# A change to a kernel

A Trainium2 kernel in Tile. Each change is traced through the code before it is run; then its result is given, and at the end why.

## The inputs

From the reference program:

~~~python
D_MODEL = 1024
BATCH = 1
SEQ = 512
DEPTH = 2
GRID_W = 64
CTX_LEN = 256
CONV_DIM = D_MODEL // 2
CONV_K = 31
D_INNER = D_MODEL
SSM_HEAD_DIM = 64
N_SSM_HEADS = D_INNER // SSM_HEAD_DIM
SSM_GROUPS = 4
D_STATE = 128
SSM_CONV_K = 5
CHUNK = 128
NORM_GROUP = D_INNER // SSM_GROUPS
D_XBC = D_INNER + 2 * SSM_GROUPS * D_STATE
D_MIX = CONV_DIM + D_INNER
D_PROJ = 2 * CONV_DIM + D_INNER + D_XBC + N_SSM_HEADS
D_FF = 4 * D_MODEL
DEEPNORM_ALPHA = (2 * DEPTH) ** 0.25
DEEPNORM_BETA = (8 * DEPTH) ** -0.25
LN_EPS = 1e-5
RMS_EPS = 1e-5
kernel_name = "hybrid_conformer_ssd_diffusion_block"
F32 = jnp.float32
_drawn_inputs = setup_inputs
def setup_inputs(seed: int = 0) -> dict:
    key = jax.random.key(seed)
    ks = jax.random.split(key, 26)
    def nrm(k, shape, s):
        return s * jax.random.normal(k, shape, F32)
    H = N_SSM_HEADS
    dt0 = jnp.exp(jax.random.uniform(ks[13], (DEPTH, 2, H), F32, math.log(1e-3), math.log(1e-1)))
    return {
        'x': nrm(ks[0], (BATCH, SEQ, D_MODEL), 1.0),
        'c': nrm(ks[1], (BATCH, D_MODEL), 1.0),
        'ctx': nrm(ks[2], (BATCH, CTX_LEN, D_MODEL), 1.0),
        'c_ctx': nrm(ks[3], (D_MODEL,), 1.0),
        'w_mod': nrm(ks[4], (DEPTH, D_MODEL, 6 * D_MODEL), D_MODEL ** -0.5),
        'b_mod': nrm(ks[5], (DEPTH, 6 * D_MODEL), 0.01),
        'w_in': nrm(ks[6], (DEPTH, D_MODEL, D_PROJ), D_MODEL ** -0.5),
        'conv_w': nrm(ks[7], (DEPTH, CONV_K, CONV_DIM), CONV_K ** -0.5),
        'conv_b': nrm(ks[8], (DEPTH, CONV_DIM), 0.01),
        'conv_ln_g': 1.0 + nrm(ks[9], (DEPTH, CONV_DIM), 0.01),
        'conv_ln_b': nrm(ks[10], (DEPTH, CONV_DIM), 0.01),
        'ssm_conv_w': nrm(ks[11], (DEPTH, SSM_CONV_K, D_XBC), SSM_CONV_K ** -0.5),
        'ssm_conv_b': nrm(ks[12], (DEPTH, D_XBC), 0.01),
        'dt_bias': dt0 + jnp.log(-jnp.expm1(-dt0)),
        'a_log': jnp.log(jax.random.uniform(ks[14], (DEPTH, 2, H), F32, 1.0, 16.0)),
        'd_skip': 1.0 + nrm(ks[15], (DEPTH, 2, H), 0.01),
        'ssm_norm_w': 1.0 + nrm(ks[16], (DEPTH, D_INNER), 0.01),
        'w_out': nrm(ks[17], (DEPTH, D_MIX, D_MODEL), DEEPNORM_BETA * D_MIX ** -0.5),
        'ln1_g': 1.0 + nrm(ks[18], (DEPTH, D_MODEL), 0.01),
        'ln1_b': nrm(ks[19], (DEPTH, D_MODEL), 0.01),
        'w1': nrm(ks[20], (DEPTH, D_MODEL, D_FF), D_MODEL ** -0.5),
        'w2': nrm(ks[21], (DEPTH, D_FF, D_MODEL), DEEPNORM_BETA * D_FF ** -0.5),
        'ln2_g': 1.0 + nrm(ks[22], (DEPTH, D_MODEL), 0.01),
        'ln2_b': nrm(ks[23], (DEPTH, D_MODEL), 0.01),
    }
def setup_inputs(seed=0):
    import zlib
    import numpy as np
    out = dict(_drawn_inputs(seed))
    spreads = {}
    factors = {'ctx': 5.425,
     'c_ctx': 4.271,
     'b_mod': 4.125,
     'conv_b': 8.0,
     'conv_ln_g': 200.0,
     'conv_ln_b': 200.0,
     'ssm_conv_b': 8.0,
     'd_skip': 200.0,
     'ssm_norm_w': 127.381,
     'ln1_g': 12.414,
     'ln1_b': 12.652,
     'ln2_g': 35.902,
     'ln2_b': 36.001}
    for name, (base, spread) in spreads.items():
        noise = np.random.default_rng([zlib.crc32(name.encode()), seed]).standard_normal(out[name].shape)
        drawn = base * np.exp(spread * noise) if base else spread * noise
        out[name] = __import__('jax').numpy.asarray(drawn.astype(out[name].dtype))
    for name, factor in factors.items():
        out[name] = (out[name] * factor).astype(out[name].dtype)
    return out
~~~

## The kernel

This version passes the check below. Parts that the changes do not touch are left out, as marked.

~~~python
from collections import deque
import concourse.bass as bass
import concourse.tile as tile
from concourse import mybir
from concourse._compat import with_exitstack
F32 = mybir.dt.float32
F32R = mybir.dt.float32r
I32 = mybir.dt.int32
AF = mybir.ActivationFunctionType
ALU = mybir.AluOpType
PSUM = bass.MemoryType.PSUM
DRAM = bass.MemoryType.DRAM
DM = 1024
NL = 512
NCX = 256
GRID = 64
KCONV = 31
ALPHA = 4.0 ** 0.25
EPS = 1e-5
DEPTH = 2
CW, CLG, CLB, SW, SB, CB, NW, L1G, L1B, L2G, L2B = 0, 124, 128, 132, 212, 228, 232, 240, 248, 256, 264
MB = 272
NPV = 288
HALVED = 228
GZB, XBB, YB, EB, TB, FXB, FBB, XDB, B0B, RAWB = 4, 6, 4, 3, 2, 2, 3, 2, 2, 2
BGR = 4
SQV = (1, 2, 3)
TAILV = 1
BGP = 100
GSUB = 1
DSUB = "SS"
ZLATE = (0, 1, 2, 3)
CNS = ('aa', 'aa')
CNFRONT = 0
CNP = 100
FOLD = 1
FILLO = 0
FILLM = 4
SIDE = 5
FILL = (2, 4)
LOOK = (2, 2)
GO = 3
GC = 2
BGF = (0, 0)
FSPL = (0, 0, 512, 1024)
FSTEP = 512
FORD = 1
FG = 0
SWB = 3
DTK = (5, 7)
UAT = 2
PAT = 8
SPR = 100
H0F = 1
MLAG = (0, 3)
MPRI = 0
LRES = 5
RB = 5
LATE = (0, 0, 0, 0, 0)
RGATE = 9
RBEG = 6
XSIL = ((), ())
ZSIL = ((), ())
XPO = ()
WPRI = -100
CRP = 100
OPAIRS = ((4, 6, 0, 2, 8, 10), (4, 6, 8, 0, 2, 10))
SEQF = ["s0d0", "s1d1", "o0s2", "o1d2", "r0s3", "s4d3", "t0o2d4", "o3d5", "r1o4", "o5t1", "r2", "t2"]
SEQL = ["s0", "s1d2", "s2", "s3d3", "s4", "o2d4", "o3d5", "r1o4", "o5t1", "r2", "t2"]
@with_exitstack
def block(ctx, tc, a):
    nc = tc.nc
    V, S, G, T, Q = nc.vector, nc.scalar, nc.gpsimd, nc.tensor, nc.sync
    MUL, ADD, SUB = ALU.mult, ALU.add, ALU.subtract
    const = ctx.enter_context(tc.tile_pool(name="const", bufs=1))
    small = ctx.enter_context(tc.tile_pool(name="small", bufs=2))
    rawp = ctx.enter_context(tc.tile_pool(name="rawp", bufs=RAWB))
    splp = ctx.enter_context(tc.tile_pool(name="splp", bufs=3))
    hp = ctx.enter_context(tc.tile_pool(name="hp", bufs=1))
    cap = ctx.enter_context(tc.tile_pool(name="cap", bufs=1))
    dr = ctx.enter_context(tc.tile_pool(name="dr", bufs=1, space=DRAM))
    psA = ctx.enter_context(tc.tile_pool(name="psA", bufs=4, space=PSUM))
    psB = ctx.enter_context(tc.tile_pool(name="psB", bufs=3, space=PSUM))
    psM = ctx.enter_context(tc.tile_pool(name="psM", bufs=1, space=PSUM))
    def pa():
        return psA.tile([128, 512], F32, tag="A", name="pa")
    CNB = [{"a": pa, "b": lambda: pb(), "m": lambda: psM.tile([128, 512], F32, tag="M", name="pc")}[x] for x in "".join(CNS)]
    def pb():
        return psB.tile([128, 512], F32, tag="B", name="pb")
    cst = const.tile([128, 656], F32, name="cst")
    ident, triU, triL, ones, mean_m = (cst[:, i * 128:(i + 1) * 128] for i in range(5))
    sel = cst[:, 640:656]
    pv = const.tile([128, DEPTH, NPV], F32, name="pv")
    pr = const.tile([128, DEPTH, 3, 32], F32, name="pr")
    cst2 = const.tile([128, 8, 32], F32, name="cst2")
    modT = const.tile([128, DEPTH, 3, 2, 16], F32, name="modT")
    dsum = const.tile([128, DEPTH, 16], F32, name="dsum")
    wdt = const.tile([128, DEPTH, 8, 32], F32, name="wdt")
    nhalf = const.tile([128, 8], F32, name="nhalf")
    G.memset(nhalf, -0.5)
    cc = const.tile([128, 8, 2], F32, name="cc")
    Q.dma_start(cc, a["cc"])
    cth = const.tile([128, 8, 2], F32, name="cth")
    S.activation(cth, cc, AF.Tanh, scale=0.5)
    V.memset(cst2, 0.0)
    V.scalar_tensor_tensor(cth, cth, 1.0, cc, op0=ADD, op1=MUL)
    V.tensor_scalar(cst2[:, :, 0:2], cth, 0.5, None, op0=MUL)
    def parameters():
        Q.dma_start(cst[:, 0:640], a["consts"][:, 0:640])
        Q.dma_start(pr, a["pr"][None].to_broadcast([128, DEPTH, 3, 32]))
        V.tensor_scalar(pv[:, :, 0:HALVED], pv[:, :, 0:HALVED], 0.5, None, op0=MUL)
        S.activation(pr[:, :, 1, :], pr[:, :, 1, :], AF.Exp)
        V.tensor_scalar(pr[:, :, 1, :], pr[:, :, 1, :], -1.0, None, op0=MUL)
        V.tensor_tensor(dsum, pr[:, :, 2, 0:16], pr[:, :, 2, 16:32], op=ADD)
    grow = dr.tile([DEPTH, 2, 2, DM], F32, name="grow")
    mod_ps = {}
    def mod_load(l, part, kt):
        c0 = part * 2048
        raw = splp.tile([128, 2048], F32, tag="spl", name="mraw")
        Q.dma_start(raw, a["w_mod"][l, kt * 128:(kt + 1) * 128, c0:c0 + 2048])
        return raw
    def mod_step(l, part, kt, raw=None):
# ... lines 123 to 125 left out
        if kt == 0:
            mod_ps[l, part] = psM.tile([128, 512], F32, tag="M", name="pm")
        ps = mod_ps[l, part]
# ... lines 129 to 133 left out
        ms = small.tile([128, 512], F32, tag="misc", name="ms")
        bias = small.tile([128, 512], F32, tag="misc", name="bias")
# ... lines 136 to 139 left out
        V.tensor_tensor(ms, ps, bias, op=ADD)
        tp = pb()
        for q in range(4):
            T.transpose(tp[:, q * 128:(q + 1) * 128], ms[:, q * 128:(q + 1) * 128], ident)
# ... lines 144 to 155 left out
    def later(lag, fn, group=None):
        side.append((clock["t"] + lag, fn, group))
    def tick(mod_ok=True):
        clock["t"] += 1
        n = 2 if len(side) > SIDE else 1
        while n and side and side[0][0] <= clock["t"]:
            side.popleft()[1]()
            n -= 1
        if bg:
            p = tc.cur_priority
            tc.cur_priority = p + BGP
            for _ in range(clock["bg"]):
                if bg:
                    bg.popleft()()
            tc.cur_priority = p
        if mod_wait and mod_wait[0][0] <= clock["t"]:
            mod_step(*mod_wait.popleft()[1])
        if mod_ok and fill and clock["t"] % clock["fill"] == 0:
            f = fill.popleft()
            lag = MLAG[state["x"] is not None]
            if lag:
                mod_wait.append((clock["t"] + lag, (*f, ahead(MPRI, mod_load, *f))))
            else:
                mod_step(*f)
    def mod_rest():
        while mod_wait:
            mod_step(*mod_wait.popleft()[1])
        while fill:
            mod_step(*fill.popleft())
    def flush(group=None):
        while bg and group is None:
            bg.popleft()()
        while side and (group is None or any(x[2] == group for x in side)):
            side.popleft()[1]()
    def modvec(l, which, r, lng, lnb):
        sh = modT[:, l, 0, r, 0:8] if which == 0 else modT[:, l, 1, r, 8:16]
        sc = modT[:, l, 0, r, 8:16] if which == 0 else modT[:, l, 2, r, 0:8]
        A = small.tile([128, 8], F32, tag="mvA", name="mvA", bufs=4)
        B = small.tile([128, 8], F32, tag="mvB", name="mvB", bufs=4)
# ... lines 195 to 201 left out
        nB = small.tile([128, 8], F32, tag="mvN", name="mvN", bufs=4)
        V.tensor_scalar(nB, B, -1.0, None, op0=MUL)
        return A, B, nB
    def ahead(n, fn, *args):
        p = tc.cur_priority
        tc.cur_priority = p - n
        r = fn(*args)
        tc.cur_priority = p
        return r
# ... lines 211 to 228 left out
    def sub_engine(u, i):
        if u[0] in ("in", "z"):
            return G if i % GSUB == 0 else V
        if u[0] == "out":
            return G if plan.index(u) % GO == 0 and not ostate["late"] else V
        return V
    ostate = {"late": True, "n": 0}
    def emit_unit():
        i = state["next"]
        u = plan[i]
        if u[0] == "out" and state["hid"] is not None and i % 2:
            raw = state["hid"].tile([128, 1024], F32, tag="raw", name="raw", bufs=2)
        else:
            raw = rawp.tile([128, 1024], F32, tag="raw", name="raw")
# ... lines 243 to 245 left out
        Q.dma_start(dst, unit_src(u))
        if u[0] == "w2" and u[1] == DEPTH - 1 and u[2] == 7 and FOLD:
            g = state["gate"][:, None, u[3] * 512:(u[3] + 1) * 512].to_broadcast([128, 2, 512])
            (G if FOLD == 1 else V).tensor_tensor(dst, dst, g, op=MUL)
        state["n"] += 1
        if state["x"] is not None and state["n"] % 4 == 0:
            s = state["x"].tile([128, 2, 1024], F32R, tag="splx", name="splx")
        else:
            s = splp.tile([128, 2, 1024], F32R, tag="spl", name="spl")
# ... lines 255 to 258 left out
    def weight(u, look=None):
        if look is None:
            look = LOOK[state["x"] is not None]
        i = state["used"]
        assert plan[i] == u, (plan[i], u)
        while state["next"] < min(len(plan), i + 1 + look):
            ahead(WPRI, emit_unit)
        state["used"] += 1
        return ready.pop(i)
    PASSES = ((0, 0), (0, 1), (1, 0))
    def rsqrt(v, n, tag):
        y = small.tile([128, max(n, 2)], F32, tag=tag + "y", name="rsy")[:, 0:n]
        G.tensor_tensor(y, v, nhalf[:, 0:n], op=ALU.pow)
        return y
    def split_h(Hd, kt, t0, n, src, A, B, tmp, E=V, j=None, nB=None):
        j = kt if j is None else j
        hi = Hd[:, kt, 0, t0:t0 + n]
        S.activation(hi, src, AF.Identity, bias=B[:, j:j + 1], scale=A[:, j:j + 1])
        if nB is None:
            V.tensor_scalar(tmp, src, A[:, j:j + 1], B[:, j:j + 1], op0=MUL, op1=ADD)
            E.tensor_tensor(Hd[:, kt, 1, t0:t0 + n], tmp, hi.bitcast(F32), op=SUB)
        else:
            S.activation(tmp, hi.bitcast(F32), AF.Identity, bias=nB[:, j:j + 1])
            V.scalar_tensor_tensor(Hd[:, kt, 1, t0:t0 + n], src, A[:, j:j + 1], tmp, op0=MUL, op1=SUB)
    def col_matmul(ps, n, w, H):
        for kt in range(8):
            for i, (x, y) in enumerate(PASSES):
                T.matmul(ps[:, :n], lhsT=w[:, x, kt * 128:(kt + 1) * 128], rhs=H[:, kt, y, :],
                         start=(kt == 0 and i == 0), stop=(kt == 7 and i == 2))
    ccat = dr.tile([8, 128, NCX], F32, name="ccat")
    NT = NCX + NL
    NCH = NT // 128
    def dt_products(l, ps, n, H, half=None):
        for i in range(4) if half is None else (2 * half, 2 * half + 1):
            for j in range(4):
                kt = 4 * (i // 2) + j
                T.matmul(ps[32 * j:32 * j + 32, :n], lhsT=wdt[:, l, kt], rhs=H[:, kt, i % 2, :].bitcast(F32),
                         start=(i == 0), stop=(i == 3), tile_position=(0, 32 * j))
    def mixer(l, full, Hc, Hl, m1, m2, head=None):
        c_out = 0 if full else 2
        n_lo = 0 if full else NCX
        segs = ([(Hc, 0, NCX)] if full else []) + [(Hl, NCX, NL)]
        both = [(Hc, 0, NCX), (Hl, NCX, NL)]
        h4 = "p (h e) -> p h e"
        catc = cap.tile([128, 4 * NT + 8 * NL], F32, tag="CA", name="cat")
        conf_acc = catc[:, 0:4 * NT].rearrange("p (m t) -> p m t", m=4)
        cat_y = catc[:, 4 * NT:].rearrange("p (k t) -> p k t", k=8)
        def st(nm):
            return small.tile([128, 2, NCH, 16], F32, tag="d_" + nm, name="d_" + nm, bufs=1)
        D = {}
        def dt_unit():
            w = NCH * 16
            dtT = m2.tile([128, NT], F32, tag="t", name="dtT", bufs=TB)
            for q, (H, t0, n) in enumerate(both):
                if head is not None:
                    ps = head["dt"][q]
                else:
                    ps = pa()
                    dt_products(l, ps, n, H)
                S.copy(dtT[:, t0:t0 + n], ps[:, :n])
            def heads():
                tp = pb()
                for c in range(NCH):
                    T.matmul(tp[:, c * 16:(c + 1) * 16], lhsT=dtT[:, c * 128:(c + 1) * 128], rhs=sel, start=True,
# ... lines 323 to 338 left out
                V.scalar_tensor_tensor(x, x, 0.0, ln, op0=ALU.max, op1=ADD)
                dt = st("dt")
                V.tensor_tensor(dt, x, e, op=SUB)
                qs = st("qs")
                S.activation(qs, dt, AF.Ln)
                for d in range(2):
                    V.tensor_tensor(u[:, d], dt[:, d],
                                    pr[:, l, 1, None, 16 * d:16 * d + 16].to_broadcast([128, NCH, 16]), op=MUL)
                D.update(dt=dt, qs=qs, dA=u)
            def sums():
                dA = D["dA"]
                cps = pb()
                T.matmul(cps[:, 0:w], lhsT=triU, rhs=dA[:, 0].rearrange("p c h -> p (c h)"), start=True, stop=True)
                T.matmul(cps[:, w:2 * w], lhsT=triL, rhs=dA[:, 1].rearrange("p c h -> p (c h)"), start=True, stop=True)
# ... lines 353 to 364 left out
                for c in range(NCH):
                    S.activation(cdec[:, 1, (1 if c < 2 else 7) - c], tov[:, 1, c], AF.Exp)
                V.tensor_tensor(dte, dte, D["dt"], op=MUL)
                ecs = st("ecs")
                S.activation(ecs, cs, AF.Exp)
                D.update(cs=cs, dte=dte, cdec=cdec, ecs=ecs)
            def rows():
                scr = dr.tile([2, 16, NT], F32, name=f"cs_{l}")
                for d in range(2):
                    cT = m2.tile([128, NT], F32, tag="t", name="cT", bufs=TB)
                    for c0, c1 in ((0, 3), (3, 6)):
                        tp = pb()
                        for c in range(c0, c1):
                            T.transpose(tp[0:16, (c - c0) * 128:(c - c0 + 1) * 128], D["cs"][:, d, c, :], ident)
                        S.copy(cT[0:16, c0 * 128:c1 * 128], tp[0:16, 0:(c1 - c0) * 128])
                    Q.dma_start(scr[d], cT[0:16, :])
                D["scr"] = scr
            heads()
            sums()
            rows()
            tick()
        R = 12 if full else 8
        vps = []
        for _ in range(2):
            vp = m1.tile([128, R, GRID + KCONV - 1], F32, tag="vp", name="vp", bufs=2)
            G.memset(vp, 0.0)
            vps.append(vp)
        accs = [conf_acc[:, m, n_lo:NT] for m in range(4)]
        def conf(m, done=None):
            done_ = m == 0 and head is not None
            if done_:
                pA = head["A"]
            else:
                wA = weight(("in", l, m))
                pA = []
                for H, t0, n in segs:
                    ps = pa()
                    col_matmul(ps, n, wA, H)
                    pA.append(ps)
                tick()
                wG = weight(("in", l, 4 + m))
            t = m2.tile([128, NT], F32, tag="t", name="t", bufs=TB)
            for q, (H, t0, n) in enumerate(segs):
                if done_:
                    ps = head["G"][q]
                else:
                    ps = pa()
                    col_matmul(ps, n, wG, H)
                S.activation(t[:, t0:t0 + n], ps[:, :n], AF.Tanh, scale=0.5)
            while len(bg) > KCONV:
                bg.popleft()()
            vp = vps[m % 2]
            if full:
                for r in range(4):
                    lo, hi = max(0, 64 * r - 15), min(NCX, 64 * r + 79)
                    V.scalar_tensor_tensor(vp[:, r, 15 + lo - 64 * r:15 + hi - 64 * r], t[:, lo:hi], 1.0,
                                           pA[0][:, lo:hi], op0=ADD, op1=MUL)
            V.scalar_tensor_tensor(vp[:, R - 8:, 15:15 + GRID], t[:, NCX:].rearrange("p (r w) -> p r w", w=GRID), 1.0,
                                   pA[-1].rearrange("p (r w) -> p r w", w=GRID), op0=ADD, op1=MUL)
            cw = pv[:, l, CW + m * KCONV:CW + (m + 1) * KCONV]
            o = accs[m].rearrange("p (r w) -> p r w", w=GRID)
            run = {"o": o}
            def tap(j):
                if j == 0:
                    if not full:
                        pc = psM.tile([128, 512], F32, tag="M", name="pc")
                        run["o"] = pc.rearrange("p (r w) -> p r w", w=GRID)
                    V.tensor_scalar(run["o"], vp[:, :, 0:GRID], cw[:, 0:1], pv[:, l, CB + m:CB + m + 1], op0=MUL,
                                    op1=ADD)
                else:
                    V.scalar_tensor_tensor(o if j == KCONV - 1 else run["o"], vp[:, :, j:j + GRID], cw[:, j:j + 1],
                                           run["o"], op0=MUL, op1=ADD)
            for j in range(KCONV):
                bg.append(lambda j=j: tap(j))
            if done is not None:
                bg.append(done)
            tick()
        def conf_norm():
            X = {}
            spans = ([(0, NCX)] if full else []) + [(NCX, NL)]
            ch = range(c_out, NCH)
            def centre():
                for t0, n in spans:
                    ps = CNB[2 * l]()
                    for m in range(4):
                        T.matmul(ps[:, :n], lhsT=mean_m, rhs=conf_acc[:, m, t0:t0 + n], start=(m == 0), stop=(m == 3))
                    for m in range(4):
                        V.tensor_tensor(conf_acc[:, m, t0:t0 + n], conf_acc[:, m, t0:t0 + n], ps[:, :n], op=SUB)
            def variance():
                pv_ = CNB[2 * l + 1]()
                for m in range(4):
                    sq = m2.tile([128, NT], F32, tag="t", name="sq", bufs=TB)
# ... lines 457 to 460 left out
                var = small.tile([128, NCH], F32, tag="cvar", name="cvar", bufs=1)
                if not full:
                    V.memset(var, 1.0)
                V.tensor_reduce(var[:, c_out:],
# ... lines 465 to 468 left out
            def apply():
                prs = []
                for t0, n in spans:
                    ps = CNB[2 * l]()
                    for c in range(t0 // 128, (t0 + n) // 128):
                        o = c * 128 - t0
                        T.matmul(ps[:, o:o + 128], lhsT=X["y"][:, c:c + 1].to_broadcast([128, 128]), rhs=ident,
                                 start=True, stop=True)
                    prs.append((ps, t0, n))
                for m in range(4):
                    for ps, t0, n in prs:
# ... lines 480 to 482 left out
                    t = m2.tile([128, NT], F32, tag="t", name="t", bufs=TB)
# ... lines 484 to 487 left out
                def low(f):
                    p = tc.cur_priority
                    tc.cur_priority = p + CNP
                    f()
                    tc.cur_priority = p
# ... lines 493 to 499 left out
        def xbc_tile(kt, parts, f):
            wt = weight(("in", l, 8 + kt))
            w = pv[:, l, SW + kt * 5:SW + kt * 5 + 5]
            for H, t0, n in parts:
                ps = pa()
                col_matmul(ps, n, wt, H)
                S.activation(f[:, t0:t0 + n], ps[:, :n], AF.Identity, bias=pv[:, l, SB + kt:SB + kt + 1],
                             scale=w[:, 2:3])
# ... lines 508 to 513 left out
            t = m2.tile([128, NT], F32, tag="t", name="tm", bufs=TB)
# ... lines 515 to 517 left out
        def feat(tag, bufs):
            return m2.tile([128, NT], F32, tag=tag, name=tag, bufs=bufs)
        def prep(g, P):
            flush(("x", l, g - 1))
            xs = []
            for i in range(2):
                xs.append(xbc_tile(2 * g + i, both, m1.tile([128, NT], F32, tag="fx", name="fx", bufs=FXB)))
# ... lines 525 to 531 left out
            P["B"] = xbc_tile(8 + g, both, feat("fb", FBB))
            def xb_tiles(c):
                tp = pb()
                for i, s in enumerate((xs[0], xs[1], P["B"])):
                    T.transpose(tp[:, i * 128:(i + 1) * 128], s[:, c * 128:(c + 1) * 128], ident)
                xb = m2.tile([128, 384], F32, tag="xb", name="xb", bufs=XBB)
                S.copy(xb, tp[:, 0:384])
                P["XB"][c] = xb
# ... lines 540 to 543 left out
            P["C"] = xbc_tile(12 + g, segs, feat("fb", FBB))
            tick()
        def prep_z(g, P):
            w0 = weight(("z", l, g, 0))
            w1 = weight(("z", l, g, 1))
            for c2 in range(c_out // 2, 3):
                ps = pa()
                H, t0 = (Hc, 0) if c2 == 0 else (Hl, NCX)
                for cc_ in range(2):
                    o = (2 * c2 + cc_) * 128 - t0
                    for kt in range(8):
                        w = (w0, w1)[kt // 4]
                        k4 = kt % 4
                        for i, (x, y) in enumerate(PASSES):
                            T.matmul(ps[:, cc_ * 256:(cc_ + 1) * 256], lhsT=H[:, kt, y, o:o + 128],
                                     rhs=w[:, x, k4 * 256:(k4 + 1) * 256],
                                     start=(kt == 0 and i == 0), stop=(kt == 7 and i == 2))
                z = m2.tile([128, 512], F32, tag="gz", name="gz", bufs=GZB)
                S.activation(z, ps, AF.Tanh, scale=0.5)
                if g in ZSIL[l]:
                    zc = m2.tile([128, NT], F32, tag="t", name="zc", bufs=TB)
# ... lines 565 to 570 left out
        def put_y(kt, c2, src, w):
            if c2 == 0:
                t = m2.tile([128, NT], F32, tag="t", name="yst", bufs=TB)
                S.activation(t[:, 0:256], src, AF.Copy, scale=w)
                Q.dma_start(ccat[kt], t[:, 0:256])
            else:
                S.activation(cat_y[:, kt, (c2 - 1) * 256:c2 * 256], src, AF.Copy, scale=w)
        def ssd(g, P):
            hs = 4 * g
            E2 = V if g == 3 and TAILV else G
            X = dict(W=[None] * NCH, cbd=[None] * NCH, y=[None] * NCH, ss=[None] * 3)
            def rev(k):
                return (1 if k < 2 else 7) - k
            def states(k):
                if k == 0:
                    X["H"] = m2.tile([128, 5, 512], F32, tag="hst", name="hst", bufs=1)
                Hs = X["H"]
                cf, cb = k, rev(k)
                xd = m2.tile([128, 2, 256], F32, tag="xd", name="xd", bufs=XDB)
                for d, c in ((0, cf), (1, cb)):
                    G.tensor_tensor(xd[:, d].rearrange(h4, h=4), P["XB"][c][:, 0:256].rearrange(h4, h=4),
                                    D["dte"][:, d, c, hs:hs + 4, None].to_broadcast([128, 4, 64]), op=MUL)
                ps = pb()
                for d, c in ((0, cf), (1, cb)):
                    T.matmul(ps[:, d * 256:(d + 1) * 256], lhsT=P["XB"][c][:, 256:384], rhs=xd[:, d],
# ... lines 596 to 604 left out
            def decay(c):
                B0 = m2.tile([128, 4, 128], F32, tag="b0", name="b0", bufs=B0B)
                E = m2.tile([128, 4, 128], F32, tag="E", name="E", bufs=EB)
# ... lines 608 to 613 left out
                            (G if DSUB[d] == "G" else V).tensor_scalar(
                                t[:, h], t[:, h], D["cs"][:, d, c, hs + h:hs + h + 1], 0.0, op0=SUB, op1=ALU.min)
                        S.activation(t[:, h], t[:, h], AF.Exp, scale=-1.0 if DSUB[d] == "S" else 1.0,
                                     bias=D["qs"][:, d, c, hs + h:hs + h + 1])
                V.copy_predicated(E, triU.bitcast(I32)[:, None, :].to_broadcast([128, 4, 128]), B0)
                pcb = pb()
                T.matmul(pcb[:, 0:128], lhsT=P["B"][:, c * 128:(c + 1) * 128], rhs=P["C"][:, c * 128:(c + 1) * 128],
                         start=True, stop=True)
                cbd = m2.tile([128, 8], F32, tag="cbd", name="cbd", bufs=4)
                V.scalar_tensor_tensor(B0[:, 0], pcb[:, 0:128], 1.0, ident, op0=MUL, op1=MUL, accum_out=cbd[:, 4:5])
                V.scalar_tensor_tensor(cbd[:, 0:4], D["dt"][:, 1, c, hs:hs + 4], cbd[:, 4:5], dsum[:, l, hs:hs + 4],
                                       op0=MUL, op1=ADD)
                V.tensor_tensor(E, E, pcb[:, None, 0:128].to_broadcast([128, 4, 128]), op=MUL)
                W = E
                X["W"][c], X["cbd"][c] = W, cbd
            def output(c):
                Hs = X["H"]
                x = P["XB"][c][:, 0:256]
                W = X["W"][c]
                pd = pb()
                for h in range(4):
                    T.matmul(pd[:, h * 64:(h + 1) * 64], lhsT=W[:, h], rhs=x[:, h * 64:(h + 1) * 64],
                             start=True, stop=True)
                dirs = [(d, k) for d, k in ((0, c), (1, rev(c))) if k > 0]
                po = pb()
                for d, k in dirs:
                    T.matmul(po[:, d * 256:(d + 1) * 256], lhsT=P["C"][:, c * 128:(c + 1) * 128],
                             rhs=Hs[:, k - 1, d * 256:(d + 1) * 256], start=True, stop=True)
                d0, d1 = dirs[0][0], dirs[-1][0] + 1
                to = m2.tile([128, 2, 256], F32, tag="xd", name="to", bufs=XDB)
# ... lines 644 to 646 left out
                y = m2.tile([128, 256], F32, tag="y", name="y", bufs=YB)
# ... lines 648 to 653 left out
                if c % 2 == 0:
                    X["ss"][c // 2] = m2.tile([128, 2], F32, tag="ssq", name="ssq", bufs=3)
                S.activation(to[:, 0], y, AF.Square, scale=1.0 / 16, accum_out=X["ss"][c // 2][:, c % 2:c % 2 + 1])
                X["y"][c] = y
            def normalise(c2):
                ss = X["ss"][c2]
                G.tensor_scalar(ss, ss, 4 * EPS, None, op0=ADD)
                rs = rsqrt(ss, 2, "yr")
                for cc_ in range(2):
                    y = X["y"][2 * c2 + cc_]
                    S.activation(y, y, AF.Copy, scale=rs[:, cc_:cc_ + 1])
            def store(c2):
                tp = pb()
                for cc_ in range(2):
                    y = X["y"][2 * c2 + cc_]
                    for i in range(2):
                        T.transpose(tp[:, i * 256 + cc_ * 128:i * 256 + (cc_ + 1) * 128], y[:, i * 128:(i + 1) * 128],
                                    ident)
                for i in range(2):
                    put_y(2 * g + i, c2, tp[:, i * 256:(i + 1) * 256], pv[:, l, NW + 2 * g + i:NW + 2 * g + i + 1])
# ... lines 674 to 683 left out
        for g in range(4):
            if g < 3:
                conf(g + 1, conf_norm if g == 2 else None)
            if g == 0 and not full:
                dt_unit()
            P = dict(XB=[None] * NCH, gz=[None] * 3)
# ... lines 690 to 699 left out
    def mixer_plan(l):
        u = []
        for g in range(4):
            for m in {0: (0, 1), 1: (2,), 2: (3,), 3: ()}[g]:
                u += [("in", l, m), ("in", l, 4 + m)]
            u += [("in", l, 8 + 2 * g), ("in", l, 9 + 2 * g), ("in", l, 16 + g),
                  ("in", l, 20 + g), ("z", l, g, 0), ("z", l, g, 1)]
        return u
    def load_row(op, tag, src):
        t = op.tile([128, DM], F32, tag=tag, name=tag, bufs=1)
        Q.dma_start(t, src.to_broadcast([128, DM]))
        return t
    def new_stats():
        return small.tile([128, 2, 2, 6], F32, tag="bst", name="bst", bufs=3)
    def row_rstd(st, j0=0, n=2):
        mv = small.tile([128, 2, 2], F32, tag="bmv", name="bmv")
        for j in range(n):
            V.bn_aggr(mv[:, j], st[:, j0 + j])
        ve = small.tile([128, 2], F32, tag="bve", name="bve")[:, 0:n]
        V.tensor_scalar(ve, mv[:, 0:n, 1], EPS, None, op0=ADD)
        return mv, rsqrt(ve, n, "ln")
    def row_norm(st, rts):
        mv, y = row_rstd(st)
        nb = small.tile([128, 2], F32, tag="bnb", name="bnb")
        V.scalar_tensor_tensor(nb, mv[:, :, 0], -1.0, y, op0=MUL, op1=MUL)
        for j in range(2):
            S.activation(rts[j], rts[j], AF.Identity, bias=nb[:, j:j + 1], scale=y[:, j:j + 1])
    def to_feature(rts, Hd, t0, AB, group):
        n = 256
        def piece(k2):
            tp = pb()
            for i in range(2):
                kt = 2 * k2 + i
                for j, rt in enumerate(rts):
                    T.transpose(tp[:, i * 256 + j * 128:i * 256 + (j + 1) * 128], rt[:, kt * 128:(kt + 1) * 128], ident)
            for i in range(2):
                tmp = small.tile([128, 512], F32, tag="misc", name="tmp")
                split_h(Hd, 2 * k2 + i, t0, n, tp[:, i * 256:i * 256 + n], AB[0], AB[1], tmp[:, :n],
                        nB=AB[2])
        for k2 in range(4):
            later(0, lambda k2=k2: piece(k2), group)
    def outproj(l, cats, is_ctx, t0, pairs, xsrc, xdst, op, o2, group):
# ... lines 742 to 746 left out
        def split(kt, cl):
            cr = op.tile([128, 2, 512], F32R, tag="cr", name="cr", bufs=2)
# ... lines 749 to 754 left out
            for b0, b1, src in srcs:
                S.copy(cr[:, 0, b0:b1], src)
                ostate["n"] += 1
                (G if not ostate["late"] and ostate["n"] % GC == 0 else V).tensor_tensor(cr[:, 1, b0:b1], src, cr[:, 0, b0:b1].bitcast(F32), op=SUB)
            return cr
        def load_ctx(kp):
            if not is_ctx or kp < 4:
                return None
            cl = op.tile([128, 2, 256], F32, tag="cl", name="cl", bufs=2)
            Q.dma_start(cl, ccat[kp - 4:kp - 2].rearrange("k p t -> p k t"))
            return cl
        def load_res():
            flush(group)
            for j in range(nt):
                rt = o2.tile([128, DM], F32, tag="r", name="r", bufs=RB)
                Q.dma_start(rt, xsrc[j * 128:(j + 1) * 128, :])
                rts.append(rt)
        def matmuls(ps, cr, w, kp, k):
            for j in range(nt):
                for i, (x, y) in enumerate(PASSES):
                    T.matmul(ps[j], lhsT=cr[:, y, j * 128:(j + 1) * 128], rhs=w[:, x, k * 512:(k + 1) * 512],
                             start=(kp == OPAIRS[l][0] and k == 0 and i == 0), stop=(kp == OPAIRS[l][-1] and k == 1 and i == 2))
        def evacuate(ps, hf):
            sl = slice(hf * 512, (hf + 1) * 512)
            for j in range(nt):
                tmp = small.tile([128, 512], F32, tag="misc", name="tmp")
                V.tensor_tensor(tmp, ps[j], pairs[j // 2][0][:, sl], op=MUL)
                V.scalar_tensor_tensor(rts[j][:, sl], rts[j][:, sl], ALPHA, tmp, op0=MUL, op1=ADD)
                V.bn_stats(sts[j // 2][:, j % 2, hf], rts[j][:, sl])
        if nt == 4:
            for hf in range(2):
                ps = [pa() for _ in range(nt)]
                ostate["late"] = bool(LATE[hf])
                for kp in OPAIRS[l]:
# ... lines 789 to 798 left out
        else:
            pss = [[pa() for _ in range(nt)] for _ in range(2)]
            ostate["late"] = bool(LATE[2 if l == 0 else 3 if t0 == 0 else 4])
            for kp in OPAIRS[l]:
# ... lines 803 to 821 left out
    def mlp(l, Hc, Hl, begin, residual, finish, fp):
# ... lines 823 to 825 left out
        acc_ = cap.tile([128, 4 * NT + 8 * NL], F32, tag="CA", name="acc")
        acc = acc_[:, 0:6 * DM].rearrange("p (t c) -> p t c", t=6)
        def act(hd, ps, c0, c1, m_):
            rl = fp.tile([128, 768], F32, tag="rl", name="rl", bufs=2)
            for p, a0, a1 in ps:
                S.activation(rl[:, a0 - c0:a1 - c0], p, AF.Relu)
            m = c1 - c0
            S.activation(hd[:, 0, c0:c1], rl[:, :m], AF.Square)
            (V if m_ in SQV else G).tensor_tensor(rl[:, :m], rl[:, :m], rl[:, :m], op=MUL)
            V.tensor_tensor(hd[:, 1, c0:c1], rl[:, :m], hd[:, 0, c0:c1].bitcast(F32), op=SUB)
        def new_hid():
            return fp.tile([128, 2, 768], F32R, tag="hid", name="hid", bufs=4)
        def cols(ps, w, H, t0, t1):
            for kt in range(8):
                for i, (x, y) in enumerate(PASSES):
                    T.matmul(ps, lhsT=w[:, x, kt * 128:(kt + 1) * 128], rhs=H[:, kt, y, t0:t1],
                             start=(kt == 0 and i == 0), stop=(kt == 7 and i == 2))
        def second(hid, ws, t):
            ps = pa()
            for k in range(4):
                for i, (x, y) in enumerate(PASSES):
                    T.matmul(ps, lhsT=hid[k][:, y, t * 128:(t + 1) * 128],
                             rhs=ws[k // 2][:, x, (k % 2) * 512:(k % 2 + 1) * 512],
                             start=(k == 0 and i == 0), stop=(k == 3 and i == 2))
            return ps
        for ch in range(8):
# ... lines 852 to 854 left out
            if ch == 0:
                ws = []
                for m in range(4):
                    w = weight(("w1", l, m), 0)
                    ws.append(w)
                    hd = new_hid()
                    hid.append(hd)
                    ps = pa()
                    parts = []
                    if Hc is not None:
                        cols(ps[:, 0:256], w, Hc, 0, 256)
                        parts.append((ps[:, 0:256], 0, 256))
                        tick(False)
                    cols(ps[:, 256:512], w, Hl, 0, 256)
                    parts.append((ps[:, 256:512], n0, n0 + 256))
                    act(hd, parts, 0, n0 + 256, m)
                    tick(False)
                flush("h")
                for m in range(4):
                    ps = pa()
                    cols(ps[:, 0:256], ws[m], Hl, 256, 512)
                    act(hid[m], [(ps[:, 0:256], n0 + 256, n)], n0 + 256, n, m)
                    tick(False)
            else:
                for m in range(4):
                    w = weight(("w1", l, ch * 4 + m))
                    hd = new_hid()
                    hid.append(hd)
                    parts = []
                    if Hc is not None:
                        ps = pa()
                        cols(ps[:, 0:256], w, Hc, 0, 256)
                        parts.append((ps[:, 0:256], 0, 256))
                    ps = pa()
                    cols(ps, w, Hl, 0, 512)
                    parts.append((ps, n0, n))
                    act(hd, parts, 0, n, m)
                    tick()
# ... lines 893 to 905 left out
            else:
                ws = [weight(("w2", l, ch, hf, i), 3 - 2 * hf - i) for hf in range(2) for i in range(2)]
                for p in range(ntok // 2) if Hc is None else (1, 2, 0):
                    ts = (2 * p, 2 * p + 1)
                    for t, hf in ([(t, hf) for t in ts for hf in range(2)] if Hc is None and FORD else
                                  [(t, hf) for hf in range(2) for t in ts]):
                        ps = second(hid, ws[2 * hf:2 * hf + 2], t)
                        finish(t, acc[:, t, :], ps, hf, slice(hf * 512, (hf + 1) * 512))
                        tick()
    for l in range(DEPTH):
        last = l == DEPTH - 1
        plan += mixer_plan(l)
        if not last:
            plan += [("out", l, hf, k) for hf in range(2) for k in OPAIRS[l]]
        for _ in range(2 if last else 1):
            plan += [("out", l, hf, k) for k in OPAIRS[l] for hf in range(2)]
        for ch in range(8):
            plan += [("w1", l, ch * 4 + m) for m in range(4)]
            plan += [("w2", l, ch, hf, i) for hf in range(2) for i in range(2)]
    xT = cap.tile([128, 4 * NT + 8 * NL], F32, tag="CA", name="xT")[:, 0:8 * NT].rearrange("p (k t) -> p k t", k=8)
    Hc = hp.tile([128, 8, 2, NCX], F32R, tag="Hc", name="Hc")
    Hl = hp.tile([128, 8, 2, NL], F32R, tag="Hl", name="Hl")
    spans0 = ((Hc, 0, NCX, 1), (Hl, NCX, NL, 0))
    head = dict(dt=[pb(), pb()], A=[pa(), pa()], G=[pa(), pa()])
    with tc.manual_schedule(engines={nc.tensor.engine}), tc.tile_pool(name="start", bufs=1) as sp:
        chunk = {}
        def chunk_load(kt):
            raw = sp.tile([128, 8, 2, 128], F32, tag="w", name="w0", bufs=SWB)
            Q.dma_start(raw, a["w_m0"][kt].rearrange("p (k h c) -> p k h c", k=8, h=2))
            Q.dma_start(xT[:, kt, :], a["xT"][128 * kt:128 * (kt + 1), :])
            chunk[kt] = raw
        def chunk_products(kt):
            ps = psM.tile([128, 512], F32, tag="M", name="pm")
            for i in range(2):
                for j in range(4):
                    T.matmul(ps[32 * j:32 * j + 32, 0:256], lhsT=cst2[:, 2 * j + i, :],
                             rhs=chunk[kt][:, 2 * j + i].rearrange("p h c -> p (h c)"),
                             start=(i == 0), stop=(i == 1), tile_position=(0, 32 * j))
            ms = sp.tile([128, 256], F32, tag="ms", name="ms", bufs=2)
            S.copy(ms, ps[:, 0:256])
            chunk[kt] = ps, ms
        def chunk_split(kt):
            ps, ms = chunk.pop(kt)
            for h in range(2):
                T.matmul(ps[:, 256 + 2 * h:258 + 2 * h], lhsT=ms[:, h * 128:(h + 1) * 128], rhs=sel[:, 0:2],
                         start=True, stop=True)
            AB = sp.tile([128, 2, 2], F32, tag="AB", name="AB", bufs=2)
            V.tensor_scalar(AB[:, 0], ps[:, 256:258], pv[:, 0, MB + kt:MB + kt + 1], None, op0=ADD)
            V.tensor_scalar(AB[:, 1], ps[:, 258:260], pv[:, 0, MB + 8 + kt:MB + 9 + kt], 1.0, op0=ADD, op1=ADD)
            for Hd, t0, n, r in spans0:
                tmp = sp.tile([128, 512], F32, tag="tmp", name="tmp", bufs=2)
                split_h(Hd, kt, 0, n, xT[:, kt, t0:t0 + n], AB[:, 1], AB[:, 0], tmp[:, :n],
                        G if kt in XPO and r == 0 else V, j=r)
        def head_products(kt, key):
            w = wA if key == "A" else wG
            for q, (H, t0, n, _) in enumerate(spans0):
                for i, (x, y) in enumerate(PASSES):
                    T.matmul(head[key][q][:, :n], lhsT=w[:, x, kt * 128:(kt + 1) * 128], rhs=H[:, kt, y, :],
                             start=(kt == 0 and i == 0), stop=(kt == 7 and i == 2))
        chunk_load(0)
        Q.dma_start(cst[:, 640:656], a["consts"][:, 640:656])
        Q.dma_start(pv, a["pv"].rearrange("l p n -> p l n"))
        wdraw = small.tile([128, DEPTH, 128], F32, tag="misc", name="wdraw")
# ... lines 969 to 972 left out
        for kt in range(1, SWB):
# ... lines 974 to 976 left out
            chunk_load(kt)
        wA = weight(plan[0], 0)
        wG = weight(plan[1], 0)
        for kt in range(2):
            chunk_products(kt)
            chunk_split(kt)
        for kt in range(8):
# ... lines 984 to 987 left out
            elif kt + SWB == 8:
                emit_unit()
            if kt == 0 and H0F:
                head_products(kt, "A")
            if kt < 6:
                ahead(SPR, chunk_products, kt + 2)
            if kt > 0 or not H0F:
                head_products(kt, "A")
            if kt < 6:
                ahead(SPR, chunk_split, kt + 2)
            head_products(kt, "G")
            if kt in DTK:
                for q, (H, t0, n, _) in enumerate(spans0):
                    dt_products(0, head["dt"][q], n, H, DTK.index(kt) if len(DTK) == 2 else None)
    xcur = a["xin"]
    for l in range(DEPTH):
        last = l == DEPTH - 1
        with tc.tile_pool(name=f"m2_{l}", bufs=1, reuse_waits="tile") as m2:
            with tc.tile_pool(name=f"m1_{l}", bufs=1, side="right", reuse_waits="tile") as m1:
                flush()
                if l == 0:
                    fill.extend((0, p_, kt) for p_ in (1, 2) for kt in range(8))
                    clock["fill"] = FILL[0]
                cats = mixer(l, not last, Hc, Hl, m1, m2, head if l == 0 else None)
                mod_rest()
            op = tc.alloc_tile_pool(name=f"o_{l}", bufs=1, side="right", reuse_waits="tile")
            x1 = dr.tile([NT, DM], F32, name=f"x1_{l}")
            ABl = modvec(l, 1, 0, pv[:, l, L1G:L1G + 8], pv[:, l, L1B:L1B + 8])
            if not last:
                ABc = modvec(l, 1, 1, pv[:, l, L1G:L1G + 8], pv[:, l, L1B:L1B + 8])
            flush()
        with tc.tile_pool(name=f"x_{l}", bufs=1, reuse_waits="tile") as sx, \
                tc.tile_pool(name=f"o2_{l}", bufs=1, reuse_waits="tile") as o2:
            state["x"] = sx
            state["hid"] = op
            if not last:
                fill.extend((1, p_, kt) for p_ in range(3) for kt in range(8))
                clock["fill"] = FILLO or 10 ** 6
            grl = load_row(o2, "gr2", grow[l, 0, 0:1])
            nHl = hp.tile([128, 8, 2, NL], F32R, tag="Hl", name="Hl")
            if not last:
                grc = load_row(o2, "gr", grow[l, 0, 1:2])
                nHc = hp.tile([128, 8, 2, NCX], F32R, tag="Hc", name="Hc")
# ... lines 1031 to 1039 left out
            def rows2():
                if late:
                    return
                late["lg1"] = load_row(o2, "lg", a["lnr"][l, 0:1])
                late["lb1"] = load_row(o2, "lb", a["lnr"][l, 1:2])
                late["l"] = load_row(o2, "gr2", grow[l, 1, 0:1])
                state["gate"] = late["l"]
                if not last:
                    late["c"] = load_row(o2, "gr", grow[l, 1, 1:2])
                    late["AB"] = [modvec(l + 1, 0, r, pv[:, l, L2G:L2G + 8], pv[:, l, L2B:L2B + 8]) for r in (1, 0)]
            x2 = None if last else dr.tile([NT, DM], F32, name="x2")
# ... lines 1051 to 1053 left out
            def where(t):
                rows2()
                if last:
                    return late["l"], NCX + t * 128
                return late["c" if t < 2 else "l"], t * 128
            def residual(t, ac, sl):
                mod_rest()
                grw_, src = where(t)
                xt = o2.tile([128, DM], F32, tag="r", name="xt", bufs=RB)
                Q.dma_start(xt[:, 0:512], x1[src:src + 128, sl])
                G.tensor_tensor(xt[:, 0:512], xt[:, 0:512], late["lg1"][:, sl], op=MUL)
                G.tensor_tensor(xt[:, 0:512], xt[:, 0:512], late["lb1"][:, sl], op=ADD)
                (G if RGATE == 0 or t % RGATE == 0 else V).tensor_tensor(ac, ac, grw_[:, sl], op=MUL)
                V.scalar_tensor_tensor(ac, xt[:, 0:512], ALPHA, ac, op0=MUL, op1=ADD)
                if t == n_tok - 1 and sl.stop == DM:
                    late["lg"] = load_row(o2, "lg", a["lnr"][l, 2:3])
                    late["lb"] = load_row(o2, "lb", a["lnr"][l, 3:4])
            def finish(t, ac, ps, hf, sl):
                p = t // 2
                tmp = ps
                if not (last and FOLD):
                    tmp = small.tile([128, 512], F32, tag="misc", name="tmp")
                    V.tensor_tensor(tmp, ps, where(t)[0][:, sl], op=MUL)
                V.tensor_tensor(ac[:, sl], ac[:, sl], tmp, op=ADD)
                if p not in sts:
                    sts[p] = (new_stats(), [])
                V.bn_stats(sts[p][0][:, t % 2, hf], ac[:, sl])
                if hf == 0:
                    return
                if last:
# ... lines 1084 to 1093 left out
                    nb = small.tile([128, 2], F32, tag="bnb", name="bnb")[:, 0:1]
# ... lines 1095 to 1099 left out
                    return
                sts[p][1].append(ac)
                if t % 2 == 0:
                    return
                mine = sts[p][1]
                row_norm(sts[p][0], mine)
                if p == 0:
                    nH["c"] = hp.tile([128, 8, 2, NCX], F32R, tag="Hc", name="Hc")
                elif "l" not in nH:
                    nH["l"] = hp.tile([128, 8, 2, NL], F32R, tag="Hl", name="Hl")
                for j in range(2):
                    rt = o2.tile([128, DM], F32, tag="r", name="xn", bufs=RB)
# ... lines 1112 to 1115 left out
            state["hid"] = None
            op.release()
            fp = tc.alloc_tile_pool(name=f"f_{l}", bufs=1, side="right", reuse_waits="tile")
            mlp(l, None if last else Hc, Hl, rows2, residual, finish, fp)
            state["x"] = None
            if not last:
                Hc, Hl = nH["c"], nH["l"]
                xcur = x2
        fp.release()
_ORDER = ["consts", "pv", "pr", "cc", "xT", "xin", "w_m0", "w_mod", "b_mod", "w_col", "w_z", "w_dt", "w_out", "w1c", "w2", "lnr"]
def layout(i):
# ... lines 1127 to 1129 left out
    L = w_in.shape[0]
    def cols(w, n):
        k = w.shape[1] // 128
        m = w.shape[2] // n
        return np.ascontiguousarray(
            w.reshape(L, k, 128, m, n).transpose(0, 3, 2, 1, 4)).reshape(L, m, 128, k * n)
# ... lines 1136 to 1138 left out
    d["consts"] = np.concatenate(
        [np.eye(128, dtype=f32), np.triu(one), np.tril(one), one, np.full((128, 128), 1.0 / 512, f32),
         np.tile(np.eye(16, dtype=f32), (8, 1))], axis=1)
    def feat(v):
        return v.reshape(L, -1, 128).transpose(0, 2, 1)
# ... lines 1144 to 1150 left out
    d["cc"] = np.stack([f("c")[0].reshape(8, 128).T, f("c_ctx").reshape(8, 128).T], axis=2)
    d["xin"] = np.concatenate([f("ctx")[0], f("x")[0]], axis=0)
    d["xT"] = np.ascontiguousarray(d["xin"].T)
    d["w_mod"] = f("w_mod")
# ... lines 1155 to 1166 left out
def build(arrays):
    import concourse.bacc as bacc
    nc = bacc.Bacc("TRN2", target_bir_lowering=False, num_devices=1)
    a = {k: nc.dram_tensor(k, v.shape, mybir.dt.from_np(v.dtype), kind="ExternalInput").ap() for k, v in arrays.items()}
    a["out"] = nc.dram_tensor("out", (NL, DM), F32, kind="ExternalOutput").ap()
    with tile.TileContext(nc) as tc:
        block(tc, a)
    return nc
def kernel(**inputs):
    from concourse.bass_utils import run_bass_kernel_spmd
    arrays = layout(inputs)
    nc = build(arrays)
    r = run_bass_kernel_spmd(nc, [arrays], core_ids=[0])
    return r.results[0]["out"].reshape(1, NL, DM)
~~~

## The check

Each version is built for the chip and then run in the instruction-level simulator with its race detector on. The run must end, and the outputs must be finite and agree with the reference within bounds. A version can fail by a data race, a semaphore race, a deadlock, NaN or inf, wrong values, a read of memory that it has not written, or a refusal by the build. The simulator fills memory that was never written with NaN and refuses most reads of bytes that still belong to an earlier tile. Tile gives a tile its slot at its first write; tiles of one tag take their slots in the order in which the code first writes them, while other ready work may be reordered; a deadlock over slots is found when the kernel is built.

## Change 1, to the kernel above

~~~diff
--- before.py
+++ after.py
@@ -79,9 +79,10 @@
     hp = ctx.enter_context(tc.tile_pool(name="hp", bufs=1))
     cap = ctx.enter_context(tc.tile_pool(name="cap", bufs=1))
     dr = ctx.enter_context(tc.tile_pool(name="dr", bufs=1, space=DRAM))
-    psA = ctx.enter_context(tc.tile_pool(name="psA", bufs=4, space=PSUM))
-    psB = ctx.enter_context(tc.tile_pool(name="psB", bufs=3, space=PSUM))
+    psA = ctx.enter_context(tc.tile_pool(name="psA", bufs=3, space=PSUM))
+    psB = ctx.enter_context(tc.tile_pool(name="psB", bufs=2, space=PSUM))
     psM = ctx.enter_context(tc.tile_pool(name="psM", bufs=1, space=PSUM))
+    psC = ctx.enter_context(tc.tile_pool(name="psC", bufs=1, space=PSUM))
     def pa():
         return psA.tile([128, 512], F32, tag="A", name="pa")
     CNB = [{"a": pa, "b": lambda: pb(), "m": lambda: psM.tile([128, 512], F32, tag="M", name="pc")}[x] for x in "".join(CNS)]
@@ -396,19 +397,18 @@
                 pA = head["A"]
             else:
                 wA = weight(("in", l, m))
-                pA = []
+                pA, pG = [], []
                 for H, t0, n in segs:
                     ps = pa()
-                    col_matmul(ps, n, wA, H)
-                    pA.append(ps)
+                    pA.append(ps[:, 0:n])
+                    pG.append(ps[:, 512 - n:512] if n < 512 else pa())
+                    col_matmul(pA[-1], n, wA, H)
                 tick()
                 wG = weight(("in", l, 4 + m))
             t = m2.tile([128, NT], F32, tag="t", name="t", bufs=TB)
             for q, (H, t0, n) in enumerate(segs):
-                if done_:
-                    ps = head["G"][q]
-                else:
-                    ps = pa()
+                ps = head["G"][q] if done_ else pG[q]
+                if not done_:
                     col_matmul(ps, n, wG, H)
                 S.activation(t[:, t0:t0 + n], ps[:, :n], AF.Tanh, scale=0.5)
             while len(bg) > KCONV:
@@ -426,9 +426,8 @@
             run = {"o": o}
             def tap(j):
                 if j == 0:
-                    if not full:
-                        pc = psM.tile([128, 512], F32, tag="M", name="pc")
-                        run["o"] = pc.rearrange("p (r w) -> p r w", w=GRID)
+                    pc = psC.tile([128, 1024], F32, tag="C", name="pc")
+                    run["o"] = pc[:, 0:64 * R].rearrange("p (r w) -> p r w", w=GRID)
                     V.tensor_scalar(run["o"], vp[:, :, 0:GRID], cw[:, 0:1], pv[:, l, CB + m:CB + m + 1], op0=MUL,
                                     op1=ADD)
                 else:
@@ -926,7 +925,8 @@
     Hc = hp.tile([128, 8, 2, NCX], F32R, tag="Hc", name="Hc")
     Hl = hp.tile([128, 8, 2, NL], F32R, tag="Hl", name="Hl")
     spans0 = ((Hc, 0, NCX, 1), (Hl, NCX, NL, 0))
-    head = dict(dt=[pb(), pb()], A=[pa(), pa()], G=[pa(), pa()])
+    hc, ha, hg = pa(), pa(), pa()
+    head = dict(dt=[pb(), pb()], A=[hc[:, 0:256], ha], G=[hc[:, 256:512], hg])
     with tc.manual_schedule(engines={nc.tensor.engine}), tc.tile_pool(name="start", bufs=1) as sp:
         chunk = {}
         def chunk_load(kt):
~~~

### Trace

1. The hunks, in order.
 - Pools: `psA` goes from 4 to 3 slots and `psB` from 3 to 2, `psM` stays at 1, and a new `psC` has `bufs=1`.
 - `conf`, products: for the 256-column segment, the A and gate products share one `pa()` tile, at columns 0:256 and 256:512. The 512-column segment takes two tiles.
 - `conf`, gate: `ps` comes from `head["G"]` or `pG`.
 - `tap`: the running sum always goes to a `psC` tile [128, 1024], tag "C", viewed as R rows of 64.
 - `head`: `hc` carries both `A[0]` (0:256) and `G[0]` (256:512). `ha` and `hg` carry the latent products.

2. PSUM space. A [128, 512] F32 tile is 2048 bytes, one bank. The `psC` tile is 4096 bytes, two banks. The sum is 3 + 2 + 1 + 2 = 8 banks per partition, and there are 8. It fits exactly.

3. Is the `psC` operand legal? For layer 0, R = 12, so the view has 768 columns and crosses from one bank to the next along the partition. For layer 1, R = 8 and 512 columns are used. Each tap is a VectorE op with `vp` in SBUF and `run["o"]` in PSUM, so it has at most one PSUM tensor input, and its writes are F32. Tap 0 writes all R*64 columns before tap 1 reads them, and tap 30 writes `o` in SBUF. The taps of channel m are queued in `bg` ahead of those of m+1, so one slot turns over in order. `while len(bg) > KCONV` only drains older entries. This closes.

4. `conf` away from the head, layer 0, m = 1. Trip 0 has n = 256: `ps` is tile 1, `pA[0]` is 0:256, `pG[0]` is 256:512, and all 24 A matmuls run. Trip 1 has n = 512: `pA[1]` is tile 2 and `pG[1]` is a new `pa()`. Does the gate's `start=True` damage A in the shared bank? It clears written-bits but not data, and the A group of tile 1 had its stop before `wG` is used. VectorE later reads data that is intact. In layer 1 only the 512 segment exists, giving two tiles. `pG` is undefined when `done_` is true, but the conditional expression then takes `head["G"]`. Three slots suffice here.

5. The head has the same sharing, but in what order? `H0F` is 1. At kt = 0, `head_products(0, "A")` writes `hc[:, 0:256]` with `start` on i == 0. Then `head_products(0, "G")` writes `hc[:, 256:512]`, again with `start` on i == 0. The Trainium skill, on PSUM, says that a first matmul clears the bits of the whole 2 KiB bank on the quadrants written. A's bits at 0:256 are therefore clear while its group is open. At kt = 1, A's first pass has `start=False`, finds the bits clear and overwrites, so the three kt = 0 passes are lost. From kt = 2 to 7, A accumulates normally. G keeps all 8 kt because no later start falls in that bank. So on a chip `A[0]` would lack one eighth of its contraction: a finite wrong value in the context gating of channel tile 0. This is a real fault if the kernel gets as far as running.

6. The `psB` cut. `head["dt"]` holds both slots from kt = 5 of the start section on. The visible head code takes its other PSUM tiles from `psA` and `psM`. `dt_unit` copies both with `S.copy` before `heads()` asks for a `pb()`. `output` holds `pd` and `po`, which is two. `decay` shows one, `pcb`, and `store` one. The printed lines show no need for three at once.

7. The `psA` cut: who holds more than three? `conf_norm`'s `apply` gathers one tile per span in `prs`, two in layer 0. It is attached to the last `conf`, so it competes with short-lived single tiles. In `mlp`, `second` takes one tile and the products take one or two. These close.

8. `outproj` remains. In the `nt == 4` branch the lines are `ps = [pa() for _ in range(nt)]` and then `for kp in OPAIRS[l]`. The other branch has `pss = [[pa() for _ in range(nt)] for _ in range(2)]`. The definition of `nt` is left out. `evacuate` indexes `pairs[j // 2]` and `sts[j // 2][:, j % 2, hf]`, so row tiles come two to a pair; the smaller case is nt = 2, and 2 * 2 = 4. Both branches ask for four tiles of tag "A".

9. Must the four be live together? `matmuls` sets `start` only at `kp == OPAIRS[l][0]` and k == 0, and `stop` only at `kp == OPAIRS[l][-1]` and k == 1. Each tile accumulates over all six pairs.
 - First kp of the `nt == 4` branch, kp = 4: j = 0, 1, 2 first-write tiles 1, 2 and 3, which fill the three slots. j = 3 first-writes tile 4 and needs a slot.
 - A slot is freed only after `evacuate` reads `ps[0]`, which follows that tile's final matmul at kp = 10.

10. Could the scheduler run `ps[0]`'s remaining kps ahead and so free its slot? The `cr` tile is `op.tile(..., tag="cr", bufs=2)`. The first `cr` is read by all four j, so it cannot be released before j = 3 runs. The second kp's `cr` can fill the other slot, but its j = 3 matmul also needs tile 4. The third kp's `cr` needs the first to be released, which needs tile 4. Tile 4 needs `evacuate` of tile 1, which needs the third to sixth `cr`. The cycle closes whatever the reordering.

11. The other branch behaves alike: two halves of two tiles accumulate across the same kp list, split through the same two-slot `cr`. Its call lines are left out, but `start` and `stop` are on the first and last kp for it too. With three slots the fourth accumulator again has no home until the list ends.

12. Is there an earlier failure at build? The bank total is exact, and the new operands are F32 with VectorE, ScalarE or TensorE on PSUM. No GpSimd op receives a PSUM view from the changed lines, since the taps use V and the gate uses S.

13. Ranking. The slot cycle in `outproj` is certain on every schedule and is found while the kernel is built. The fault in `hc` would only show in a run, after the build. The forecast is that the build stops on a deadlock over the "A" slots, with the written-bit fault hidden behind it.

Verdict before the run: it deadlocks (chance of passing: 2 in 100).

### Result

The version deadlocked.

~~~text
DeadlockException: Deadlock detected!
Tile cr_4656 (needed by I-4657, InstTensorCopy from kernel.py::755) is waiting for a slot of tag 'cr' (without tag= or offset=, a tile's tag is its name) of pool 'o_0' (bufs=2); all of that tag's slots are held by cr_4615, cr_4632.
Tile spl_4692 (needed by I-4693, InstTensorCopy from kernel.py::256) is waiting for a slot of tag 'spl' (without tag= or offset=, a tile's tag is its name) of pool 'splp' (bufs=3); all of that tag's slots are held by spl_3951, spl_3956, spl_4612.
Tile raw_4872 (needed by I-4873, InstDMACopy from kernel.py::247) is waiting for a slot of tag 'raw' (without tag= or offset=, a tile's tag is its name) of pool 'rawp' (bufs=2); all of that tag's slots are held by raw_4690, raw_4762.
Tile pa_4607 (needed by I-4629, InstMatmult from kernel.py::774) is waiting for a slot of tag 'A' of pool 'psA' (bufs=3); all of that tag's slots are held by pa_4604, pa_4605, pa_4606.
Tile cl_4801 (needed by I-4802, InstDMACopy from kernel.py::763) is waiting for a slot of tag 'cl' (without tag= or offset=, a tile's tag is its name) of pool 'o_0' (bufs=2); all of that tag's slots are held by cl_4649, cl_4760.
Tile raw_4913 (needed by I-4914, InstDMACopy from kernel.py::247) is waiting for a slot of tag 'raw' (without tag= or offset=, a tile's tag is its name) of pool 'o_0' (bufs=2); all of that tag's slots are held by raw_4725, raw_4803.
Tile r_5497 (needed by I-5498, InstDMACopy from kernel.py::769) is waiting for a slot of tag 'r' (without tag= or offset=, a tile's tag is its name) of pool 'o2_0' (bufs=5); all of that tag's slots are held by r_4842, r_4844, r_4846, r_4848, r_5495.
Tile splx_4805 (needed by I-4806, InstTensorCopy from kernel.py::256) is waiting for a slot of tag 'splx' (without tag= or offset=, a tile's tag is its name) of pool 'x_0' (bufs=1); all of that tag's slots are held by splx_4653.
[cut]
~~~

## Trying a fix

Steps 8 to 10 found this: `pa_4607`, needed at line 774, waits behind three `psA` holders, and `cr_4656`, at line 755, behind both `cr` slots. The repair lends the idle `psC` slot as fourth accumulator. It also separates step 5's shared bank. The message is cut.

~~~diff
--- before.py
+++ after.py
@@ -783,5 +783,5 @@
         if nt == 4:
             for hf in range(2):
-                ps = [pa() for _ in range(nt)]
+                ps = [pa() for _ in range(nt - 1)] + [psC.tile([128, 1024], F32, tag="C", name="pc")[:, 0:512]]
                 ostate["late"] = bool(LATE[hf])
                 for kp in OPAIRS[l]:
@@ -797,5 +797,6 @@
                 tick()
         else:
-            pss = [[pa() for _ in range(nt)] for _ in range(2)]
+            pss = [[pa() for _ in range(nt)],
+                   [pa() for _ in range(nt - 1)] + [psC.tile([128, 1024], F32, tag="C", name="pc")[:, 0:512]]]
             ostate["late"] = bool(LATE[2 if l == 0 else 3 if t0 == 0 else 4])
             for kp in OPAIRS[l]:
@@ -926,6 +927,7 @@
     Hl = hp.tile([128, 8, 2, NL], F32R, tag="Hl", name="Hl")
     spans0 = ((Hc, 0, NCX, 1), (Hl, NCX, NL, 0))
-    hc, ha, hg = pa(), pa(), pa()
-    head = dict(dt=[pb(), pb()], A=[hc[:, 0:256], ha], G=[hc[:, 256:512], hg])
+    hc = psC.tile([128, 1024], F32, tag="C", name="hc")
+    ha, hg = pa(), pa()
+    head = dict(dt=[pb(), pb()], A=[hc[:, 0:256], ha], G=[hc[:, 512:768], hg])
     with tc.manual_schedule(engines={nc.tensor.engine}), tc.tile_pool(name="start", bufs=1) as sp:
         chunk = {}
~~~

Each `outproj` branch now takes three `psA` slots and the `psC` slot, which the drained taps have left. The head's context groups lie in the two banks of `psC`, so neither start clears the other's bits, and gating reads them before tap 0 needs the slot. PSUM stays at eight banks. The remaining risk is a left-out line that needs three `psB` tiles at once, or more than three `psA` tiles; the printed lines show none, so a pass is likely. Chance of passing: 82 in 100.

The patched version passed the check.

The run confirms the patch in the simulator; the patched version was not run on a chip. It cures the fault: four accumulators now have four slots, and the taps stay in PSUM. It gives up `psC` as the taps' own: the head and `outproj` now take turns with them in its one slot. That `nt` is 4 or 2 rests on a left-out line. No run tested the `head` hunk alone.

## Why change 1 failed

The rule comes from the code, and the message bears it out: every PSUM tile that is still accumulating keeps its slot, so where one shared stream of operands feeds several open tiles of a tag, and the stream's own slots are too few to hold it whole, the tag needs a slot for each of those tiles. Before the change `psA` had `bufs=4`, exactly what the untouched `outproj` lines ask for.

On a chip. The build stops while the instructions are being ordered, so no program exists and nothing reaches a chip.

The trace in hindsight. The forecast was right. Steps 8 to 10 decided it: four open accumulators, three slots, and `cr` closing the cycle.

Step 10 miscounts `cr`. The `cr` in the other slot is likely the first kp's second, not "the second kp's", and "the third kp's `cr`" is likely the second kp's first one: `matmuls` takes k 0 and 1 for each kp, and cl_4649 falls between cr_4632 and cr_4656. "third to sixth" is then third to twelfth, six kp times two.

Steps 8 and 11 rested on left-out lines for `nt` and the second branch, whose deadlock was not run. Steps 6 and 7 rested partly on left-out bodies. The patched version keeps two `psB` slots and three `psA` slots and passes, which bears both out for it.

Step 5's second fault follows from the printed order and the Trainium skill's page on PSUM. No run showed it: the stopped build hid it, and the patched version separates the two groups in the same try.

To carry over. When a change takes slots from a PSUM pool, count in every user of its tag, untouched functions included, how many tiles must be held at once, from first write to last read, and follow the operand tiles they share.
